# A change to a kernel

A Trainium2 kernel in Tile for eight cores. Each change is traced through the code before it is run; then its result is given, and at the end why.

## The inputs

From the reference program:

~~~python
D_MODEL = 1024
BATCH = 1
SEQ = 2048
DEPTH = 1
DEC_BATCH = 1
DEC_SEQ = 512
PAST_LEN = 128
HEAD_DIM = 64
A_HEADS = 8
A_WIDTH = A_HEADS * HEAD_DIM
B_HEADS = 4
B_QK_WIDTH = 2 * B_HEADS * HEAD_DIM
B_WIDTH = B_HEADS * 2 * HEAD_DIM
D_MIX = A_WIDTH + B_WIDTH
IN_SPLITS = (A_WIDTH, A_WIDTH, A_WIDTH, A_WIDTH, B_QK_WIDTH, B_QK_WIDTH, B_WIDTH, B_WIDTH)
D_IN_PROJ = A_WIDTH * 4 + B_QK_WIDTH * 2 + B_WIDTH * 2
DILATED_PATTERNS = ((128, 1), (512, 4), (2048, 16))
BAND_BLOCK = 64
DENSE_Q_BLOCK = 128
ROPE_THETA = 500000.0
ROPE_DIM = HEAD_DIM // 4
NORM_EPS = 1e-6
MASK_VALUE = -1e30
kernel_name = "hybrid_dilated_diff_encoder"
_drawn_inputs = setup_float32
def setup_float32(seed: int = 0) -> dict:
    key = jax.random.key(0)
    ks = jax.random.split(key, 16)
    f32 = jnp.float32
    return {
        "x_prompt": jax.random.normal(ks[0], (BATCH, SEQ, D_MODEL), f32),
        "x_sample": jax.random.normal(ks[1], (DEC_BATCH, DEC_SEQ, D_MODEL), f32),
        "c_prompt": jax.random.normal(ks[2], (BATCH, D_MODEL), f32),
        "c_sample": jax.random.normal(ks[3], (DEC_BATCH, D_MODEL), f32),
        "w_in": jax.random.normal(ks[4], (DEPTH, D_MODEL, D_IN_PROJ), f32) * D_MODEL ** -0.5,
        "w_out": jax.random.normal(ks[5], (DEPTH, D_MIX, D_MODEL), f32) * D_MIX ** -0.5,
        "g_pre": 1.0 + 0.02 * jax.random.normal(ks[6], (DEPTH, D_MODEL), f32),
        "g_post": 1.0 + 0.02 * jax.random.normal(ks[7], (DEPTH, D_MODEL), f32),
        "w_ada": jax.random.normal(ks[8], (DEPTH, D_MODEL, 3 * D_MODEL), f32) * (0.5 * D_MODEL ** -0.5),
        "b_ada": 0.01 * jax.random.normal(ks[9], (DEPTH, 3 * D_MODEL), f32),
        "lam_q1": 0.1 * jax.random.normal(ks[10], (DEPTH, HEAD_DIM), f32),
        "lam_k1": 0.1 * jax.random.normal(ks[11], (DEPTH, HEAD_DIM), f32),
        "lam_q2": 0.1 * jax.random.normal(ks[12], (DEPTH, HEAD_DIM), f32),
        "lam_k2": 0.1 * jax.random.normal(ks[13], (DEPTH, HEAD_DIM), f32),
        "g_sub": 1.0 + 0.02 * jax.random.normal(ks[14], (DEPTH, 2 * HEAD_DIM), f32),
    }
def setup_float32(seed=0):
    import zlib
    import numpy as np
    out = dict(_drawn_inputs(seed))
    spreads = {}
    factors = {'g_pre': 6.734,
     'g_post': 8.0,
     'b_ada': 3.918,
     'lam_q1': 8.0,
     'lam_q2': 3.569,
     'g_sub': 8.0}
    for name, (base, spread) in spreads.items():
        noise = np.random.default_rng([zlib.crc32(name.encode()), seed]).standard_normal(out[name].shape)
        drawn = base * np.exp(spread * noise) if base else spread * noise
        out[name] = __import__('jax').numpy.asarray(drawn.astype(out[name].dtype))
    for name, factor in factors.items():
        out[name] = (out[name] * factor).astype(out[name].dtype)
    return out
def setup_inputs():
    return {k: jnp.asarray(v).astype(jnp.bfloat16) for k, v in setup_float32(0).items()}
~~~

## The kernel

This version passes the check below. Parts that the changes do not touch are left out, as marked.

~~~python
import math
import numpy as np
import concourse.bass as bass
import concourse.tile as tile
from concourse import mybir
F32 = mybir.dt.float32
BF = mybir.dt.bfloat16
HF = mybir.dt.float16
ALU = mybir.AluOpType
ACT = mybir.ActivationFunctionType
AX = mybir.AxisListType
GROUP = [list(range(8))]
D = 1024
# ... lines 14 to 19 left out
SCALE = 0.125
# ... lines 21 to 43 left out
def _masks():
# ... lines 45 to 50 left out
    band = np.abs(c - n) <= 64
    same = (c - n) % 4 == 0
    m[:, 256:384] = np.where(band, 0.0, NEG)
    m[:, 384:512] = np.where(band | same, 0.0, NEG)
    m[:, 512:640] = band.astype(np.float32) + same.astype(np.float32)
    for j in (640, 896):
        m[:, j:j + 128] = np.where(n >= c, 0.0, NEG)
# ... lines 58 to 68 stand in the diff
        t = 0.0
        for d in u.get("deps", ()):
# ... lines 71 to 91 stand in the diff
                self.slots[tag].remove(min(self.slots[tag]))
# ... lines 93 to 109 stand in the diff
def kernel(tc, ins, outs):
    nc = tc.nc
    V, S, G, T, Y = nc.vector, nc.scalar, nc.gpsimd, nc.tensor, nc.sync
    lam_init = 0.8 - 0.6 * math.exp(0.0)
    import contextlib
    with contextlib.ExitStack() as st:
        P1 = st.enter_context(tc.tile_pool(name="const", bufs=1))
        W2 = st.enter_context(tc.tile_pool(name="work", bufs=2))
        PB = st.enter_context(tc.tile_pool(name="psb", bufs=2, space=bass.MemoryType.PSUM))
        PX = st.enter_context(tc.tile_pool(name="psx", bufs=2, space=bass.MemoryType.PSUM))
        PS = st.enter_context(tc.tile_pool(name="pss", bufs=2, space=bass.MemoryType.PSUM))
# ... lines 121 to 123 left out
        DR = st.enter_context(tc.tile_pool(name="dr", bufs=1, space=bass.MemoryType.DRAM))
        st.enter_context(nc.allow_non_contiguous_dma(reason="small strided loads"))
# ... lines 126 to 136 left out
        S.dma_start(crow[0:8, :], ins["c_prompt"][0].rearrange("(k p) -> k p", p=128))
        S.dma_start(crow[8:16, :], ins["c_sample"][0].rearrange("(k p) -> k p", p=128))
        wada = PE_.tile([128, 8, 384], BF, name="wada", tag="wh")
        Y.dma_start(wada[:], ins["w_ada"][0].rearrange("(k p) c -> p k c", p=128))
        xo = PE_.tile([128, 3, D], BF, name="xo", tag="xv")
# ... lines 142 to 180 left out
        def open_block(n, shared):
            nonlocal cc
            cc = block.enter_context(tc.collective(replica_groups=GROUP, sems=n, shared_outs=shared))
            sems[:] = list(cc.sems)
        open_block(6, [modall[:], hb_f, ha_f, vr_f, recv0[:]])
        def send(out_t, in_t, **pattern):
            rs, c = sems.pop(0), cc
# ... lines 188 to 209 left out
        def own_norm(j):
# ... lines 211 to 217 left out
            pt = PX.tile([128, 8, 128], HF, name="pt", tag="ex") if j == 1 else PB.tile([128, 8, 128], HF, name="pt", tag="big")
# ... lines 219 to 272 left out
        got_a = send(ha_f, hTa[:].rearrange("p k t -> p (k t)"), repeat="R p f -> S p R f")
        V.tensor_scalar(gs8[:], gsT[:], 0.5 * (1.0 - lam_init), None, op0=ALU.mult)
        V.tensor_tensor(lt[:], lamv[:, 0::2, :], lamv[:, 1::2, :], op=ALU.mult)
        V.tensor_reduce(l2[:], lt[:], axis=AX.X, op=ALU.add)
        S.activation(l2[:], l2[:], ACT.Exp)
        V.tensor_tensor(nlam[:], l2[:, 1:2], l2[:, 0:1], op=ALU.subtract)
        V.tensor_scalar(nlam[:], nlam[:], -lam_init, None, op0=ALU.add)
# ... lines 280 to 284 left out
        lowQB = P1.tile([128, 2560], HF, name="lowQB")
# ... lines 286 to 295 left out
        G.memset(lowQB[64:128, :], 0.0)
# ... lines 297 to 300 left out
        Y.dma_start(vd[PO + 2048 + 256:SO, :], zer[0:64, 0, :])
        Y.dma_start(vd[SO + 512:PADDED, :], zer[0:64, 0, :])
        vsd = DR.tile([512, 129], BF, name="vsd")
        vBs = P1.tile([128, 4, 129], BF, name="vBs")
        got_b()
        got_a()
        od = Order(big=2, ex=2, sm=2, PT=2, qk=3, pe=6, fin=1)
# ... lines 308 to 313 stand in the diff
                for n in range(2):
                    def emit(j=j, n=n):
                        r = rows[j]
                        ht, off, sq = dst[j]
                        pv = PB.tile([128, 512], F32, name="pv", tag="big")
                        for k in range(8):
                            T.matmul(pv[0:r], ht[:, k, off:off + r], wv[:, k, 512 * n:512 * n + 512],
                                     start=(k == 0), stop=(k == 7))
                        if n == 0:
                            S.copy(vsend[0:r, :, j, 0:64], pv[0:r].rearrange("p (h e) -> p h e", h=8))
                        else:
                            vb = pv[0:r].rearrange("p (h e) -> p h e", h=4)
                            V.tensor_copy(vsend[0:r, 0::2, j, 65:193], vb)
                            S.copy(vsend[0:r, 1::2, j, 65:193], vb)
                    yield unit(emit, [("PE", 2.1), ("A", .5)] if n == 0 else [("PE", 2.1), ("V", .6), ("A", .5)],
                               deps=["hTa" if j == 1 else "hTb", "wv%d" % n], slot="big",
                               sets={"vown": 0.0} if (j, n) == (1, 1) else {})
            def emit():
                send(vr_f, vsend[:].rearrange("p r t f -> p r (t f)"), rearrange="R P S F -> S P R F")()
            yield unit(emit, [("P", .1)], deps=["vown"], sets={"vrecv": 9.0})
        hS = PE_.tile([128, 8, 512], HF, name="hS", tag="wh")
        def th_hs():
            def emit():
                for k in range(0, 8, 2):
                    V.tensor_copy(hS[:, k:k + 2, :].rearrange("p k (r t) -> p k r t", r=8),
                                  hallb[:, :, k:k + 2, 128:192].rearrange("p r k t -> p k r t"))
            yield unit(emit, [("V", 1.4)], deps=["hallb"], sets={"hS": 0.0})
        qks = {}
        def th_mm():
            for g in (4, 0, 1, 2, 3):
                for h in range(2):
                    def emit(g=g, h=h):
                        if h == 0:
                            qks[g] = WE.tile([128, 4, 256], HF, name="qk", bufs=3)
                        pp = PX.tile([128, 2, 256], F32, name="pp", tag="ex")
                        for v in range(2):
                            u = 2 * h + v
                            for k in range(8):
                                hh = hS[:, k, 128 * u:128 * u + 128] if g == 4 else \
                                    (hallb if g < 2 else halla)[:, (4 * g + u) % 8, k, 0:128]
                                T.matmul(pp[:, v, :], hh, wq[:, k, :], start=(k == 0), stop=(k == 7))
                        S.copy(qks[g][:, 2 * h:2 * h + 2, :], pp[:])
                    yield unit(emit, [("PE", 2.1), ("A", .5)], slot="ex", hold=[("qk", "qk%d" % g)] if h == 0 else [],
                               deps=["wq", "hS" if g == 4 else ("hallb" if g < 2 else "halla")],
                               sets={"mm%d" % g: 0.0} if h else {})
        def th_tr():
            for g in (4, 0, 1, 2, 3):
# ... lines 361 to 371 left out
                def trans(a, g=g):
# ... lines 373 to 392 left out
                    cp = V.tensor_copy if a == 0 else S.copy
                    cp(q_lo, src(lo, False))
                    S.copy(k_up, src(up, plain))
                    for o_, i_, p_ in ((q_up, q_lo, False), (k_lo, k_up, plain)):
                        if g < 4 and not p_:
                            for hh in range(2):
                                Y.dma_start(o_[:, hh], i_[:, hh])
                        else:
                            Y.dma_start(o_, i_)
                yield unit(lambda g=g, trans=trans: trans(1), [("PE", .6), ("A", .5), ("A", .5), ("Y", 1.6)], slot="sm",
                           deps=["rope%d" % g], sets={"B%d" % g: 4.5})
                yield unit(lambda g=g, trans=trans: trans(0), [("PE", .6), ("V", .35), ("A", .5), ("Y", 2.4)], slot="sm",
                           deps=["rope%d" % g], drop=["qk%d" % g], sets={"A%d" % g: 4.5, "tr%d" % g: 0.0})
        def th_values():
            def emit():
                for t in range(2):
                    for h in range(2):
                        c = PO + 1024 * t + 512 * h
                        Y.dma_start(vd[c:c + 512, :].rearrange("(r i) d -> i r d", i=64),
                                    vrecv[64 * h:64 * h + 64, :, t, 0:65])
                Y.dma_start(vd[SO:SO + 512, :].rearrange("(r i) d -> i r d", i=64), vrecv[0:64, :, 2, 0:65])
                Y.dma_start(vsd[:, :].rearrange("(r i) d -> i r d", i=64), vrecv[0:64, :, 2, 65:194])
            yield unit(emit, [("Y", 3.5)], deps=["vrecv", "tr3"], sets={"vd": 2.5})
        wg = P1.tile([128, 8, D], BF, name="wg", tag="wgv")
        GT = P1.tile([128, 8, 320], BF, name="GT")
        wo_box = []
        def th_gates():
            def emit():
                S.dma_start(wg[:, :, 0:512], w_r[:, :, 1536:2048])
# ... lines 422 to 438 stand in the diff
                wo_box.append(wo)
                Y.dma_start(wo[:], ins["w_out"][0].rearrange("(k p) c -> p k c", p=128))
            yield unit(emit, [("Y", .6)], deps=["G"], sets={"wo": 9.0})
        def cols(base, start, n, step):
            a = base + start
            return slice(a, a + (n - 1) * step + 1, step)
        def qtiles(seq):
            groups = []
            if seq == 0:
                for b0 in range(0, 16, 4):
                    groups.append(("W", [dict(L=16, b=b, r=0, dil=1, mi=b) for b in range(b0, b0 + 4)]))
                for r in range(4):
                    groups.append(("W", [dict(L=4, b=b, r=r, dil=4, mi=16 + 4 * r + b) for b in range(4)]))
                for r0 in range(0, 16, 4):
                    groups.append(("F", [dict(r=r, dil=16, mi=32 + r) for r in range(r0, r0 + 4)]))
            else:
                groups.append(("W", [dict(L=4, b=b, r=0, dil=1, mi=b) for b in range(4)]))
                groups.append(("H", [dict(r=r, dil=4, mi=4 + r) for r in range(4)]))
            return groups
        QO = (0, 2048)
        KO = (PO, SO)
        def qsel(tl, seq, kind, d):
            b = d.get("b", 0)
            return tl[:, cols(QO[seq], d["r"] + 128 * b * d["dil"], 128, d["dil"])]
        def ksel(tl, seq, kind, d, start, n):
            return tl[:, cols(KO[seq], d["r"] + start * d["dil"], n, d["dil"])]
        mAs = [P1.tile([128, 48], HF, name="mA0"), P1.tile([128, 8], HF, name="mA1")]
        def span(kind, d):
            lo, hi = 0, 256 if kind == "W" else 128
            if kind == "W":
# ... lines 469 to 478 stand in the diff
                half, o = i % 2, (i // 2) * w
# ... lines 480 to 485 stand in the diff
                half, o = i % 2, (i // 2) * w
                jk = W2.tile([128, 256], BF, name="jk")
                V.tensor_tensor_reduce(out=jk[:, lo:hi], in0=pm[:, half, o + lo:o + hi], in1=mask[:, lo:hi],
                                       scale=1.0, scalar=-3e38, op0=ALU.add, op1=ALU.max,
# ... lines 490 to 497 stand in the diff
            x = {}
            def one():
                x["pr"] = pr = PB.tile([n, 2, 512], F32, name="pr", tag="big")
                for u in range(4):
                    T.matmul(pr[:, 0, 128 * u:128 * u + 128], m[:, u:4 * n:4], nidf[:], start=True, stop=True)
                for r in range(4):
                    T.matmul(pr[:, 1, r::4], m[:, 4 * n + n * r:4 * n + n * r + n], nidf[:], start=True, stop=True)
                if seq == 0:
                    x["p2"] = p2 = PS.tile([n, 512], F32, name="pr2", tag="sm")
                    for i in range(32):
                        T.matmul(p2[:, 16 * i:16 * i + 16], nidf[:, i::32], m[:, 32:48], start=True, stop=True)
                with tc.high_priority():
                    if seq == 0:
                        mm1 = P1.tile([n, 512], F32, name="mm1")
                        V.tensor_copy(mm1[:], pr[:, 0, :])
                        V.tensor_tensor(mm1[:], mm1[:], pr[:, 1, :], op=ALU.min)
# ... lines 514 to 516 left out
                    else:
                        V.tensor_copy(lowQA[64:65, 2048:2560], pr[:, 0, :])
                        V.tensor_tensor(lowQA[64:65, 2048:2560], lowQA[64:65, 2048:2560], pr[:, 1, :], op=ALU.min)
            if seq == 0:
                yield unit(one, [("PE", 1.5), ("V", 1.8), ("Y", .6)], slot="big", hold=[("sm", "mxsm")], drop=["mxsm"],
                           sets={"mrowA0": 2.5})
            else:
                yield unit(one, [("PE", .6), ("V", 1.2)], slot="big", sets={"mrowA1": 0.0})
        ngs = [P1.tile([128, 4], HF, name="ng%d" % a) for a in range(5)]
        mxs = [P1.tile([128, 4, 2], F32, name="mx%d" % a) for a in range(4)]
# ... lines 527 to 549 stand in the diff
            yield unit(emit, [("V", .1)], sets={"ng%d" % a: 0.0})
            def emit():
# ... lines 552 to 559 stand in the diff
            yield from max_units(0, 0)
            yield from max_fin(4)
            yield from dil_units(1, g1, ["A4"])
            od.ev["dm1"] = od.free["V"]
            yield from max_units(0, 1)
            yield from max_fin(0)
            yield from dil_units(0, g0, ["A0", "A1", "A2", "A3"])
            od.ev["dm0"] = od.free["V"]
            for a in (1, 2, 3):
                yield from max_units(a, 0)
                yield from max_units(a, 1)
                yield from max_fin(a)
        def th_dil_fin(seq, dep):
            for u in dil_fin(seq):
                u.setdefault("deps", []).append(dep)
                yield u
        od.add(th_vown(), -1.0)
        od.add(th_hs())
        od.add(th_mm(), 0.3)
        od.add(th_tr())
        od.add(th_max(), 0.1)
        od.add(th_dil_fin(1, "dm1"))
        od.add(th_dil_fin(0, "dm0"))
# ... lines 583 to 589 stand in the diff
        WE3 = st.enter_context(tc.tile_pool(name="pework", bufs=6, reuse_waits="tile"))
        WO = st.enter_context(tc.tile_pool(name="owork", bufs=2, reuse_waits="tile"))
        WL = st.enter_context(tc.tile_pool(name="latework", bufs=2, reuse_waits="tile"))
        vd1 = PL.tile([128, 17, 65], BF, name="vd1")
        vd4 = PL.tile([128, 5, 4, 65], BF, name="vd4")
        vd16 = PL.tile([128, 16, 65], BF, name="vd16")
        vs1 = PL.tile([128, 5, 65], BF, name="vs1")
        vs4 = PL.tile([128, 4, 65], BF, name="vs4")
        gg = PL.tile([128, 2, 1152], F32, name="gg")
        xr = PL.tile([128, 3, D], BF, name="xr")
        def th_late():
            def emit():
                Y.dma_start(vd1[:], vd[PO - 64:PO - 64 + 17 * 128, :].rearrange("(c p) d -> p c d", p=128))
                Y.dma_start(vd4[:].rearrange("p c r d -> p c (r d)"),
                            vd[0:2560, :].rearrange("(c i r) d -> i c (r d)", c=5, r=4))
                Y.dma_start(vd16[:].rearrange("p r d -> p (r d)"), vd[PO:PO + 2048, :].rearrange("(j r) d -> j (r d)", r=16))
                Y.dma_start(vs1[:], vd[SO - 64:SO - 64 + 5 * 128, :].rearrange("(c p) d -> p c d", p=128))
                Y.dma_start(vs4[:].rearrange("p r d -> p (r d)"), vd[SO:SO + 512, :].rearrange("(j r) d -> j (r d)", r=4))
                Y.dma_start(vBs[:], vsd[:, :].rearrange("(c p) d -> p c d", p=128))
            yield unit(emit, [("Y", 3.0)], deps=["vd"], sets={"vlate": 4.0, "vBs": 4.0})
            def emit():
                for i, (r, sq) in enumerate(((slice(0, 128), 0), (slice(0, 64), 0), (slice(64, 128), 1))):
                    n = r.stop - r.start
                    s = min(i, 1)
                    g3 = gd[:, :].rearrange("(r s b) f -> s r (b f)", s=2, b=3)[sq, 5:8, :]
                    Y.dma_start(gg[r, s, :].rearrange("p (r x) -> p r x", r=3), g3.unsqueeze(0).to_broadcast([n, 3, 384]))
                for j, p, c in ((0, 0, 0), (0, 64, 1), (1, 0, 2), (1, 64, 4), (2, 0, 3)):
                    Y.dma_start(xr[p:p + 64, j, :], xrow(c))
            yield unit(emit, [("Y", 5.0)], deps=["mrowA0", "wo"], sets={"ggl": 7.0})
            def emit():
                for s in range(2):
                    G.tensor_tensor(gg[:, s, 128:], gg[:, s, 128:], gpost[:], op=ALU.mult)
            yield unit(emit, [("P", 4.1)], deps=["ggl"], sets={"gg": 0.0})
        send4 = PL.tile([64, 8, 192], HF, name="send4")
        sends = [tl[0:64, 0:1536].rearrange("p (r f) -> p r f", r=8) for tl in (upQA, upKA, upQB, upKB)] + [send4[:]]
        recvs = [recv0[0:64], recv0[64:128], recv1[0:64], recv2[:], recv1[64:128]]
        def scores(blocks, mask):
            pm = PX.tile([128, 512], F32, name="px", tag="ex")
            pe = WE3.tile([128, 512], BF, name="pe")
# ... lines 629 to 636 stand in the diff
                seq = 1 if a == 4 else 0
                q0 = 512 * a
                jobs = []
                pieces = []
                for dil in (1, 4):
                    if seq and dil == 4:
                        break
                    for i in range(4):
                        if i % 2 == 0:
                            bl, jb = [], []
                        b, r = (4 * a + i, 0) if dil == 1 else (a, i)
                        if seq:
                            b, r = i, 0
                        qs = lowQA[:, cols(q0, 128 * i if dil == 1 else i, 128, dil)]
                        for u in range(2):
                            o = 256 * (i % 2) + 128 * u
                            s0 = 128 * b - 64 + 128 * u
                            bl.append((lowKA[:, cols(KO[seq], r + s0 * dil, 128, dil)], qs, o, 128))
                            vt = vs1[:, b + u, :] if seq else (vd1[:, b + u, :] if dil == 1 else vd4[:, b + u, r, :])
                            oc = slice(128 * i, 128 * i + 128) if dil == 1 else slice(i, 512, 4)
                            jb.append((vt, o, 128, oc))
                        if i % 2:
                            pieces.append((bl, mK, jb, False))
                bl, jb = [], []
                for r in range(4 if seq else 16):
                    if seq:
                        bl.append((lowKA[:, cols(KO[1], r, 128, 4)], lowQA[:, cols(q0, r, 128, 4)], 128 * r, 128))
                        jb.append((vs4[:, r, :], 128 * r, 128, slice(r, 512, 4)))
                    else:
                        bl.append((lowKA[:, cols(KO[0], r, 128, 16)], lowQA[:, cols(q0, r, 32, 16)], 32 * r, 32))
                        jb.append((vd16[:, r, :], 32 * r, 32, slice(r, 512, 16)))
                mask = mH.unsqueeze(1).to_broadcast([128, 4, 128]) if seq else \
# ... lines 669 to 701 stand in the diff
                seq = 1 if a == 4 else 0
                c0 = 512 * a
# ... lines 704 to 718 stand in the diff
            for a in order:
                seq = 1 if a == 4 else 0
# ... lines 721 to 738 stand in the diff
        def th_x(order):
            for i, a in enumerate(order):
                def emit(i=i, a=a):
                    if i == 2:
                        block.close()
                        ogs.extend(WO.tile([128, 8, D], BF, name="o%d" % j, tag="o") for j in range(2))
                        open_block(5, [recv1[:], recv2[:], ogs[0][:], ogs[1][:]])
                    send(recvs[a], sends[a], rearrange="R P S F -> S P R F")()
                yield unit(emit, [("P", .3)], deps=["AV%d" % a, "D%d" % a], sets={"recv%d" % a: 5.0})
        GCOL = ((128, 192), (0, 256), (64,))
        def th_fin(j, deps):
# ... lines 750 to 752 left out
            def emit():
                x["y"] = y = WF.tile([128, D], BF, name="y")
                G.tensor_copy(y[0:r, 0:512].rearrange("p (h e) -> p h e", h=8), rv[0:r, :, 0:64])
                x["dd"] = dd = WF.tile([128, 4, 128], F32, name="dd")
                V.scalar_tensor_tensor(dd[0:r], rv[0:r, 1::2, 64:192], nlam[0:r], rv[0:r, 0::2, 64:192],
                                       op0=ALU.mult, op1=ALU.add)
                x["sv"] = sv = W2.tile([128, 4], F32, name="sv")
                junk = W2.tile([128, D], BF, name="junk", tag="junk")
                for h in range(4):
                    S.activation(junk[0:r, 0:128], dd[0:r, h, :], ACT.Square, accum_out=sv[0:r, h:h + 1])
                V.tensor_scalar(sv[0:r], sv[0:r], 1.0 / 128, EPS, op0=ALU.mult, op1=ALU.add)
                G.tensor_tensor(sv[0:r], sv[0:r], mhalf[0:r], op=ALU.pow)
            yield unit(emit, [("V", .7), ("A", 1.3), ("V", .1), ("P", 1.0)], deps=deps, hold=[("fin", "fin%d" % j)], sets={"f%d" % j: 0.0})
            def emit():
                V.tensor_tensor(x["y"][0:r, 512:1024].rearrange("p (h e) -> p h e", h=4), x["dd"][0:r],
                                x["sv"][0:r].unsqueeze(2).to_broadcast([r, 4, 128]), op=ALU.mult)
            yield unit(emit, [("V", .65)], deps=["f%d" % j], sets={"fy%d" % j: 0.0})
            def emit():
                x["yT"] = yT = WF.tile([128, 8, 128], BF, name="yT")
                pt = PS.tile([128, 8, 128], BF, name="pty", tag="sm")
                for k in range(8):
                    T.transpose(pt[:, k, 0:r], x["y"][0:r, 128 * k:128 * k + 128], idb[0:r, 0:r])
                for i, c in enumerate(GCOL[j]):
                    V.tensor_tensor(yT[:, :, 64 * i:64 * i + 64], pt[:, :, 64 * i:64 * i + 64], GT[:, :, c:c + 64], op=ALU.mult)
            yield unit(emit, [("PE", .6), ("V", .7)], slot="sm", deps=["fy%d" % j, "G"], sets={"fT%d" % j: 0.0})
            def emit():
# ... lines 779 to 784 left out
                else:
                    pg = PB.tile([128, 2, 512], F32, name="pgo", tag="big")
                    pgs = [pg[0:r, n, :] for n in range(2)]
                for n in range(2):
# ... lines 789 to 791 left out
                    S.activation(junk[0:r, 512 * n:512 * n + 512], pgs[n], ACT.Square, scale=1.0 / 32, accum_out=ss[0:r, n:n + 1])
                    V.tensor_tensor(tt[0:r, n, :], pgs[n], gg[0:r, min(j, 1), 128 + 512 * n:640 + 512 * n], op=ALU.mult)
                V.tensor_scalar(ss[0:r, 0:1], ss[0:r, 0:1], ss[0:r, 1:2], EPS, op0=ALU.add, op1=ALU.add)
                G.tensor_tensor(ss[0:r, 0:1], ss[0:r, 0:1], mhalf[0:r, 0:1], op=ALU.pow)
                V.scalar_tensor_tensor(ot[0:r], tt[0:r].rearrange("p a b -> p (a b)"), ss[0:r, 0:1], xr[0:r, j, :], op0=ALU.mult, op1=ALU.add)
            yield unit(emit, [("PE", 4.2), ("A", .6), ("V", .9), ("P", .6), ("V", 1.2)], hold=[("big", "pg%d" % j)] if j < 2 else [], drop=["fin%d" % j] + (["pg%d" % j] if j < 2 else []),
                       deps=["fT%d" % j, "wo", "gg"], sets={"fo%d" % j: 0.0})
            def emit():
                o0, ot = outs[0][0], x["ot"]
                if j == 2:
                    block.close()
                    o2 = WO.tile([64, 8, D], BF, name="o2", tag="o")
                    open_block(1, [o2[:]])
                    send(o2[:], ot[0:r], repeat="R p f -> S p R f")()
                    Y.dma_start(o0[1536:2048, :].rearrange("(r i) d -> i r d", r=8), o2[:])
                    return
                o = ogs[j]
                send(o[:], ot[:], repeat="R p f -> S p R f")()
                for h, d in enumerate((0, 512) if j == 0 else (1024, None)):
                    dst_ = outs[1][0] if d is None else o0[d:d + 512, :]
                    Y.dma_start(dst_.rearrange("(r i) d -> i r d", r=8), o[64 * h:64 * h + 64])
            yield unit(emit, [("P", .3), ("Y", 1.0)], deps=["fo%d" % j], sets={"out%d" % j: 15.0})
        order = (0, 1, 4, 2, 3)
        od.add(th_late())
        od.add(th_exp(order), 0.1)
        od.add(th_av(order), 0.2)
        od.add(th_dil(order), 0.0)
        od.add(th_x(order))
        od.add(th_fin(0, ["recv0", "recv1"]), 0.0)
# ... lines 821 to 823 stand in the diff
~~~

## The check

Each version is built for the chip and then run in the instruction-level simulator with its race detector on. The run must end, and the outputs must be finite and agree with the reference within bounds. A version can fail by a data race, a semaphore race, a deadlock, NaN or inf, wrong values, a read of memory that it has not written, or a refusal by the build. The simulator fills memory that was never written with NaN and refuses most reads of bytes that still belong to an earlier tile. Tile gives a tile its slot at its first write; tiles of one tag take their slots in the order in which the code first writes them, while other ready work may be reordered; a deadlock over slots is found when the kernel is built.

## Change 1, to the kernel above

~~~diff
--- before.py
+++ after.py
@@ -58,11 +58,12 @@
         m[:, j + 128:j + 256] = np.where(n <= c, 0.0, NEG)
     return m.astype(ml_dtypes.bfloat16)
 class Order:
+    GAP = 0.12
     def __init__(self, **slots):
         self.free = dict.fromkeys(("PE", "A", "V", "P", "Y"), 0.0)
         self.ev, self.held = {}, {}
         self.slots = {k: [0.0] * n for k, n in slots.items()}
-        self.threads = []
+        self.threads, self.pending = [], []
     def add(self, gen, pen=0.0):
         self.threads.append([pen, gen, next(gen, None)])
     def start(self, u):
@@ -71,21 +72,47 @@
             if d not in self.ev:
                 return None
             t = max(t, self.ev[d])
+        need = {}
         for tag in [u.get("slot")] + [a[0] for a in u.get("hold", ())]:
             if tag:
-                if not self.slots[tag]:
-                    return None
-                t = max(t, min(self.slots[tag]))
-        return max(t, self.free[u["st"][0][0]])
+                need[tag] = need.get(tag, 0) + 1
+        for tag, n in need.items():
+            if len(self.slots[tag]) < n:
+                return None
+            t = max(t, sorted(self.slots[tag])[n - 1])
+        return max(t, self.free[u["st"][0][0][0]])
+    def part(self, u, i, t):
+        u["emit"][i]()
+        for e, d in u["st"][i]:
+            t = max(t, self.free[e]) + d
+            self.free[e] = t
+            t += self.GAP
+        if i + 1 < len(u["emit"]):
+            self.pending.append((t, u, i + 1))
+            return
+        if u.get("slot"):
+            self.slots[u["slot"]].append(t)
+        for name in u.get("drop", ()):
+            self.slots[self.held.pop(name)].append(t)
+        for name, lat in u.get("sets", {}).items():
+            self.ev[name] = max(self.ev.get(name, 0.0), t + lat)
     def run(self, until=None):
-        while self.threads and not (until and until()):
+        while (self.threads or self.pending) and not (until and until()):
             best = None
+            for p in self.pending:
+                t = max(p[0], self.free[p[1]["st"][p[2]][0][0]])
+                if best is None or t - 0.3 < best[0]:
+                    best = (t - 0.3, t, p, None)
             for th in self.threads:
                 t = self.start(th[2])
                 if t is not None and (best is None or t + th[0] < best[0]):
-                    best = (t + th[0], t, th)
+                    best = (t + th[0], t, None, th)
             assert best, [th[2].get("deps") for th in self.threads]
-            _, t, th = best
+            _, t, p, th = best
+            if p:
+                self.pending.remove(p)
+                self.part(p[1], p[2], t)
+                continue
             u = th[2]
             tag = u.get("slot")
             if tag:
@@ -93,17 +120,7 @@
             for tg, name in u.get("hold", ()):
                 self.slots[tg].remove(min(self.slots[tg]))
                 self.held[name] = tg
-            u["emit"]()
-            for e, d in u["st"]:
-                t = max(t, self.free[e]) + d
-                self.free[e] = t
-                t += 0.08
-            if tag:
-                self.slots[tag].append(t)
-            for name in u.get("drop", ()):
-                self.slots[self.held.pop(name)].append(t)
-            for name, lat in u.get("sets", {}).items():
-                self.ev[name] = max(self.ev.get(name, 0.0), t + lat)
+            self.part(u, 0, t)
             th[2] = next(th[1], None)
             if th[2] is None:
                 self.threads.remove(th)
@@ -308,6 +325,8 @@
         od.free.update(PE=15.0, A=17.0, V=18.5, P=30.0, Y=19.0)
         od.ev.update(hTb=17.2, hTa=18.5, wv0=11.0, wv1=17.5, hallb=27.0, halla=36.0, wq=27.0, zero=0.0)
         def unit(emit, st, **kw):
+            if not isinstance(emit, list):
+                emit, st = [emit], [st]
             return dict(emit=emit, st=st, **kw)
         def th_vown():
             for j in (0, 2, 1):
@@ -422,17 +441,21 @@
                 S.dma_start(wg[:, :, 512:1024], w_r[:, :, 3584:4096])
             yield unit(emit, [("A", 1.2)], deps=["vown"], sets={"wg": 9.0})
             for f in range(8):
-                def emit(f=f):
+                x = {}
+                def emit(f=f, x=x):
                     pg = PS.tile([128, 320], F32, name="pg", tag="sm")
                     for k in range(8):
                         T.matmul(pg[:, 0:128], wg[:, k, 128 * f:128 * f + 128], hTa[:, k, :], start=(k == 0), stop=(k == 7))
                     for k in range(8):
                         T.matmul(pg[:, 128:320], wg[:, k, 128 * f:128 * f + 128], hTb[:, k, :], start=(k == 0), stop=(k == 7))
+                    x["pg"] = pg
+                def emit2(f=f, x=x):
+                    pg = x["pg"]
                     th = W2.tile([128, 320], F32, name="th")
                     S.activation(th[:], pg[:], ACT.Tanh, scale=0.5)
                     V.scalar_tensor_tensor(GT[:, f, :], th[:], 1.0, pg[:], op0=ALU.add, op1=ALU.mult)
                     G.tensor_scalar(GT[:, f, :], GT[:, f, :], gs8[:] if f >= 4 else 0.5, None, op0=ALU.mult)
-                yield unit(emit, [("PE", 1.35), ("A", .35), ("V", .4), ("P", 1.0)], deps=["wg"], slot="sm",
+                yield unit([emit, emit2], [[("PE", 1.4)], [("A", .32), ("V", .4), ("P", 1.0)]], deps=["wg"], slot="sm",
                            sets={"G": 0.0} if f == 7 else {})
             def emit():
                 wo = P1.tile([128, 8, D], BF, name="wo", tag="wgv")
@@ -469,10 +492,9 @@
                 lo = 64 if d["b"] == 0 else 0
                 hi = 192 if d["b"] == d["L"] - 1 else 256
             return lo, hi
-        def dil_max_group(seq, kind, grp):
+        def dil_max_group(seq, kind, grp, x):
             w = 256 if kind == "W" else 128
-            m = mAs[seq]
-            pm = PB.tile([128, 2, 512], F32, name="pm", tag="big")
+            x["pm"] = pm = PB.tile([128, 2, 512], F32, name="pm", tag="big")
             for i, d in enumerate(grp):
                 lo, hi = span(kind, d)
                 start = 128 * d["b"] - 64 if kind == "W" else 0
@@ -480,6 +502,9 @@
                 q, k = (upQA[64:128], upKA[64:128]) if half else (lowQA[0:64], lowKA[0:64])
                 T.matmul(pm[:, half, o + lo:o + hi], qsel(q, seq, kind, d),
                          ksel(k, seq, kind, d, start + lo, hi - lo), start=True, stop=True)
+        def dil_max_red(seq, kind, grp, x):
+            w = 256 if kind == "W" else 128
+            m, pm = mAs[seq], x["pm"]
             mask = {"W": mW, "F": mF, "H": mH}[kind]
             for i, d in enumerate(grp):
                 lo, hi = span(kind, d)
@@ -490,8 +515,10 @@
                                        accum_out=m[:, d["mi"]:d["mi"] + 1])
         def dil_units(seq, groups, deps):
             for kind, grp in groups:
-                yield unit(lambda kind=kind, grp=grp: dil_max_group(seq, kind, grp),
-                           [("PE", .5), ("V", 1.35 if kind == "W" else .9)], deps=deps, slot="big")
+                x = {}
+                yield unit([lambda kind=kind, grp=grp, x=x: dil_max_group(seq, kind, grp, x),
+                            lambda kind=kind, grp=grp, x=x: dil_max_red(seq, kind, grp, x)],
+                           [[("PE", .62)], [("V", 1.4 if kind == "W" else .95)]], deps=deps, slot="big")
         def dil_fin(seq):
             n = 4 if seq == 0 else 1
             m = mAs[seq]
@@ -527,23 +554,30 @@
         def max_units(a, hh):
             c0 = 512 * a
             for u in range(0, 4, 2 if a == 4 else 1):
-                def emit(u=u):
+                x = {}
+                def emit2(u=u, x=x):
+                    pm = x["pm"]
+                    if a == 4:
+                        V.tensor_reduce(ngs[a][:, u:u + 2], pm[:], axis=AX.X, op=ALU.max, negate=True)
+                    else:
+                        V.tensor_reduce(mxs[a][:, u, hh:hh + 1], pm[:].rearrange("p a b -> p (a b)"), axis=AX.X, op=ALU.max)
+                def emit(u=u, x=x):
                     q = slice(c0 + 128 * u, c0 + 128 * u + 128)
                     pm = PB.tile([128, 2, 512], F32, name="pm", tag="big")
+                    x["pm"] = pm
                     if a == 4:
                         q2 = slice(c0 + 128 * u + 128, c0 + 128 * u + 256)
                         T.matmul(pm[:, 0, :], lowQB[0:64, q], lowKB[0:64, 2048:2560], start=True, stop=True)
                         T.matmul(pm[:, 1, :], upQB[64:128, q2], upKB[64:128, 2048:2560], start=True, stop=True)
-                        V.tensor_reduce(ngs[a][:, u:u + 2], pm[:], axis=AX.X, op=ALU.max, negate=True)
                     else:
                         k = 1024 * hh
                         T.matmul(pm[:, 0, :], lowQB[0:64, q], lowKB[0:64, k:k + 512], start=True, stop=True)
                         T.matmul(pm[:, 1, :], upQB[64:128, q], upKB[64:128, k + 512:k + 1024], start=True, stop=True)
-                        V.tensor_reduce(mxs[a][:, u, hh:hh + 1], pm[:].rearrange("p a b -> p (a b)"), axis=AX.X, op=ALU.max)
                 deps = ["B4"] if a == 4 else ["B%d" % g for g in range(2 * max(hh, a // 2) + 2)]
-                yield unit(emit, [("PE", .45), ("V", 1.13)], deps=deps, slot="big")
+                yield unit([emit, emit2], [[("PE", .62)], [("V", 1.13)]], deps=deps, slot="big")
         def max_fin(a):
             c0 = 512 * a
+            x = {}
             def emit():
                 if a < 4:
                     V.tensor_reduce(ngs[a][:], mxs[a][:], axis=AX.X, op=ALU.max, negate=True)
@@ -552,8 +586,10 @@
                 pr = PS.tile([1, 512], HF, name="prb", tag="sm")
                 for u in range(4):
                     T.transpose(pr[:, 128 * u:128 * u + 128], ngs[a][:, u:u + 1], idh[:])
-                S.copy(lowQB[64:65, c0:c0 + 512], pr[:])
-            yield unit(emit, [("PE", .6), ("A", .5)], deps=["ng%d" % a], slot="sm", sets={"mrowB%d" % a: 0.0})
+                x["pr"] = pr
+            def emit2():
+                S.copy(lowQB[64:65, c0:c0 + 512], x["pr"][:])
+            yield unit([emit, emit2], [[("PE", .3)], [("A", .48)]], deps=["ng%d" % a], slot="sm", sets={"mrowB%d" % a: 0.0})
         def th_max():
             g0, g1 = qtiles(0), qtiles(1)
             yield from max_units(4, 0)
@@ -583,7 +619,6 @@
         od.add(th_values())
         od.add(th_gates(), 0.4)
         od.run(until=lambda: "B3" in od.ev and "A3" in od.ev)
-        start.close()
         early.close()
         PL = st.enter_context(tc.tile_pool(name="late", bufs=1, reuse_waits="tile"))
         WF = st.enter_context(tc.tile_pool(name="fin", bufs=1, reuse_waits="tile"))
@@ -629,8 +664,7 @@
             T.matmul(pm[:], idb[:], mask, start=True, stop=False, skip_group_check=True)
             for k, q, o, n in blocks:
                 T.matmul(pm[:, o:o + n], k, q, start=False, stop=True, skip_group_check=True)
-            S.activation(pe[:], pm[:], ACT.Exp, scale=SCALE)
-            return pe
+            return pm, pe
         AFTER = {0: [], 1: ["E10"], 4: ["E11"], 2: ["E20"], 3: ["E21"]}
         def th_dil(order):
             for a in order:
@@ -669,33 +703,42 @@
                     mF[:, 32 * a:32 * a + 32].unsqueeze(1).to_broadcast([128, 16, 32])
                 pieces.append((bl, mask, jb, seq == 1))
                 for i, (bl, mask, jb, count) in enumerate(pieces):
-                    def emit(bl=bl, mask=mask, jb=jb, count=count):
-                        pe = scores(bl, mask)
+                    x = {}
+                    def emit(bl=bl, mask=mask, x=x):
+                        x["s"] = scores(bl, mask)
+                    def emit2(jb=jb, count=count, x=x, jobs=jobs):
+                        pm, pe = x["s"]
+                        S.activation(pe[:], pm[:], ACT.Exp, scale=SCALE)
                         if count:
                             pv = pe[:].rearrange("p (a n) -> p a n", n=128)
                             V.tensor_tensor(pv, pv, cH.unsqueeze(1).to_broadcast([128, 4, 128]), op=ALU.mult)
                         jobs.extend((pe,) + j for j in jb)
-                    yield unit(emit, [("PE", .6), ("A", .52)] + ([("V", .35)] if count else []), slot="ex",
+                    yield unit([emit, emit2], [[("PE", .62)], [("A", .48)] + ([("V", .35)] if count else [])], slot="ex",
                                hold=[("pe", "pe%d_%d" % (a, i))], deps=["mrowA%d" % seq] + AFTER[a], sets={"P%d_%d" % (a, i): 0.0})
                 box = {}
                 def emit():
                     po = PS.tile([65, 512], F32, name="po", tag="sm")
                     for i, (p, vt, o, n, oc) in enumerate(jobs):
                         T.matmul(po[:, oc], vt, p[:, o:o + n], start=(i == 0), stop=(i == len(jobs) - 1), skip_group_check=True)
+                    box["po"] = po
+                def emit2(box=box):
                     box["ob"] = PL.tile([65, 512], F32, name="ob")
-                    S.copy(box["ob"][:], po[:])
-                yield unit(emit, [("PE", 1.6), ("A", .5)], slot="sm", deps=["vlate"] + ["P%d_%d" % (a, i) for i in range(len(pieces))],
+                    S.copy(box["ob"][:], box["po"][:])
+                yield unit([emit, emit2], [[("PE", 1.4)], [("A", .5)]], slot="sm", deps=["vlate"] + ["P%d_%d" % (a, i) for i in range(len(pieces))],
                            drop=["pe%d_%d" % (a, i) for i in range(len(pieces))], sets={"ob%d" % a: 0.0})
                 def emit():
                     pt = PS.tile([128, 4, 65], F32, name="pot", tag="sm")
                     for u in range(4):
                         T.transpose(pt[:, u, :], box["ob"][:, 128 * u:128 * u + 128], idf[0:65, 0:65])
+                    box["pt"] = pt
+                def emit2(a=a, box=box):
+                    pt = box["pt"]
                     rc = W2.tile([128, 4, 1], F32, name="rc4")
                     V.reciprocal(rc[:], pt[:, :, 64:65])
                     for h in range(2):
                         r = slice(64 * h, 64 * h + 64)
                         V.tensor_tensor(sends[a][:, h::2, 0:64], pt[r, :, 0:64], rc[r].to_broadcast([64, 4, 64]), op=ALU.mult)
-                yield unit(emit, [("PE", .35), ("V", .8)], slot="sm", deps=["ob%d" % a], sets={"D%d" % a: 0.0})
+                yield unit([emit, emit2], [[("PE", .3)], [("V", .8)]], slot="sm", deps=["ob%d" % a], sets={"D%d" % a: 0.0})
         pts_ = {}
         def th_exp(order):
             for a in order:
@@ -704,15 +747,17 @@
                 k0, nk = (2048, 4) if seq else (0, 16)
                 for e in range(2):
                     for kk in range(0, nk, 2):
-                        def emit(e=e, kk=kk):
+                        x = {}
+                        def emit2(a=a, e=e, kk=kk, x=x):
+                            S.activation(pts_[a, e][:, kk:kk + 2, :], x["pm"][:], ACT.Exp, scale=SCALE)
+                        def emit(e=e, kk=kk, x=x):
                             if kk == 0:
                                 pts_[a, e] = WL.tile([128, 16, 256], BF, name="PT")
-                            pm = PX.tile([128, 2, 256], F32, name="px", tag="ex")
+                            pm = x["pm"] = PX.tile([128, 2, 256], F32, name="px", tag="ex")
                             for u in range(2):
                                 T.matmul(pm[:, u, :], lowKB[:, k0 + 128 * (kk + u):k0 + 128 * (kk + u) + 128],
                                          lowQB[:, c0 + 256 * e:c0 + 256 * e + 256], start=True, stop=True)
-                            S.activation(pts_[a, e][:, kk:kk + 2, :], pm[:], ACT.Exp, scale=SCALE)
-                        yield unit(emit, [("PE", .27), ("A", .52)], slot="ex", deps=["mrowB%d" % a],
+                        yield unit([emit, emit2], [[("PE", .27)], [("A", .48)]], slot="ex", deps=["mrowB%d" % a],
                                    hold=[("PT", "PT%d%d" % (a, e))] if kk == 0 else [],
                                    sets={"E%d%d" % (a, e): 0.0} if kk == nk - 2 else {})
         def th_av(order):
@@ -721,18 +766,20 @@
                 nk = 4 if seq else 16
                 for e in range(2):
                     for v in range(2):
-                        def emit(e=e, v=v):
-                            u = 2 * e + v
-                            po = PS.tile([128, 129], F32, name="pob", tag="sm")
+                        x = {}
+                        def emit2(a=a, e=e, v=v, x=x):
+                            u, po = 2 * e + v, x["po"]
+                            rc = W2.tile([128, 1], F32, name="rc")
+                            V.reciprocal(rc[:], po[:, 128:129])
+                            V.tensor_scalar(sends[a][:, 2 * u, 64:192], po[0:64, 0:128], rc[0:64, :], None, op0=ALU.mult)
+                            V.tensor_scalar(sends[a][:, 2 * u + 1, 64:192], po[64:128, 0:128], rc[64:128, :], None, op0=ALU.mult)
+                        def emit(e=e, v=v, x=x):
+                            po = x["po"] = PS.tile([128, 129], F32, name="pob", tag="sm")
                             for kk in range(nk):
                                 vt = vBs[:, kk, :] if seq else vrecv[:, kk % 8, kk // 8, 65:194]
                                 T.matmul(po[:], pts_[a, e][:, kk, 128 * v:128 * v + 128], vt,
                                          start=(kk == 0), stop=(kk == nk - 1))
-                            rc = W2.tile([128, 1], F32, name="rc")
-                            V.reciprocal(rc[:], po[:, 128:129])
-                            V.tensor_scalar(sends[a][:, 2 * u, 64:192], po[0:64, 0:128], rc[0:64, :], None, op0=ALU.mult)
-                            V.tensor_scalar(sends[a][:, 2 * u + 1, 64:192], po[64:128, 0:128], rc[64:128, :], None, op0=ALU.mult)
-                        yield unit(emit, [("PE", .068 * nk), ("V", .7)], slot="sm",
+                        yield unit([emit, emit2], [[("PE", .068 * nk)], [("V", .85)]], slot="sm",
                                    deps=["E%d%d" % (a, e), "vBs" if seq else "vrecv"], drop=["PT%d%d" % (a, e)] if v else [],
                                    sets={"AV%d" % a: 0.0} if e and v else {})
         ogs = []
@@ -821,3 +868,4 @@
         od.add(th_fin(1, ["recv2", "recv4"]), 0.0)
         od.add(th_fin(2, ["recv3"]), 0.5)
         od.run()
+        start.close()
~~~

### Trace

1. The hunks in diff order.
 - `Order`: adds `GAP`, `pending`, a per-tag count `need`, and `part`, which emits one piece of a unit and queues the next.
 - `unit`: wraps a single emit into lists.
 - Gates: the PE piece is split from the A/V/P piece (tag `sm`).
 - Dilated maxima: matmuls are split from the V reductions (tag `big`).
 - `max_units`: same split; `max_fin`: transposes are split from the copy to `lowQB[64:65]`.
 - `start.close()` moves from before `early.close()` to after the last `od.run()`.
 - `scores`, `th_dil`, `th_exp`, `th_av`: PE pieces are split from their consumers (tags `ex`, `sm`, `pe`, `PT`).

2. PSUM slots. Question: can a third tile of a tag be written before the first tile's reader is emitted? `run` removes one entry from `slots[tag]` at piece 0, and `part` returns early at `self.pending.append((t, u, i + 1))`, so `self.slots[u["slot"]].append(t)` happens only after the last piece. With `big=2`, units 1 and 2 take both entries. Unit 3 meets `len(self.slots[tag]) < n` and yields None until a reduction is emitted. Middle and last units obey the same count, so every reader precedes the reuse in code order and the wait points backwards. No slot cycle arises here.

3. `need` for a unit with both slot and hold. `dil_fin(0)` has `slot="big"` and hold `sm`: one of each, both returned at its only piece. `sorted(...)[n - 1]` with n = 1 equals the old `min`. `self.free[u["st"][0][0][0]]` takes piece 0, stage 0, engine name, which fits the nested list.

4. Closures. A generator advances right after piece 0, so piece 1 runs with later loop values. Gates bind `f` and `x`; both dilated lambdas bind `kind`, `grp`, `x`; `max_units` binds `u`, `x`, with `a`, `hh` fixed per generator; `th_dil` binds `jb`, `count`, `x`, `jobs`, then `box`, then `a` and `box`; `th_exp` and `th_av` bind `a`, `e`, `kk` or `v`, and `x`. In `max_fin`, `x` is local to that call. Unbound names such as `c0`, `k0`, `seq`, `nk` in the first pieces are used before the generator moves.

5. Order among pending pieces on one engine. The key is `max(p[0], free) - 0.3` under a strict `<`. Earlier PE pieces have smaller `p[0]`, and ties keep list order, so exp pieces kk = 0, 2, ..., 14 leave in order. `E%d%d` is set by the last, after all sixteen column tiles of `PT` are written. The same holds for `AV%d`, and for `G` at f = 7, so `wo` (tag `wgv`) is loaded after all gate matmuls.

6. `PT` and `pe`. Both tiles are created at piece 0 and first written by `S.activation` at piece 1, in FIFO order. `PT` holds two entries, and `drop` for v = 1 comes after the reading matmuls. `pe` is dropped after the `po` unit, whose deps are all the `P` events set after `jobs.extend`. The `ob` tile is written by `emit2` of the next a only after the thread has emitted the previous `pot` transposes.

7. Events set outside a unit: `od.ev["dm1"] = od.free["V"]`. It now runs when the last dilated unit has emitted only its matmuls. Can `dil_fin(1)` read `m` before the last reductions? Take the V-bound steady state with V free at T before group k-1's reduction and T+0.95 or T+1.4 after it. Piece 0 of the last group starts at T+0.12 and ends on PE at T+0.74. For a W group the pending key is max(0.86, 1.4) - 0.3 = T+1.1, while `dil_fin` needs `dm1` = T+1.4 or later. The pending piece goes first. Only extra V work emitted in between could reverse it, since `dm1` does not move with V; the margin is a few tenths.

8. `max_fin`: `yield unit(emit, [("V", .1)], sets={"ng%d" % a: 0.0})` has no deps. It reads all of `mxs[a]`, whose column u = 3, hh = 1 is written by a piece that may still be pending. The key of this unit is free V + 0.1; the pending key is max(PE end + 0.12, free V) - 0.3. It overtakes only when PE end exceeds free V by more than 0.28. For a = 4 the reductions write `ngs[4]` directly, and `max_units(0, 0)` comes between.

9. Numbers for a = 0 to 3. V-bound: u = 3 starts at T+0.12, PE ends at T+0.74, V is free at T+1.13. Pending key T+0.83, `ng` key T+1.23: right order. If PE was busy until T+0.8 or later with a 1.4 matmul unit, PE ends past T+1.42 and the order reverses, unless the intervening V work moved V forward. A gate in that place emits its A/V piece first and lifts V to about T+1.97, which restores the order. `max_units` has penalty .1 and wins a tie with exp, so its usual wait is one .27 exp unit: PE end about T+1.0, still safe. A `po` unit (1.4) just before u = 3, hh = 1 remains a bad case. The full model order cannot be run by hand.

10. Correction to a possible mild reading of step 8: Tile orders accesses from code order, so an overtaken write would become a later write and the reduce would take unwritten columns, NaN in the simulator. It is not merely a late maximum.

11. `start.close()`. What `start` holds stands in left-out lines. The printed lines do not show whether it is memory or a scheduling context; no verdict rests on it.

12. The first `run` may stop with pending pieces, and `early.close()` follows. Those pieces touch `pm`, `pg`, `GT`, `mxs`, `ngs`, `mAs`, `lowQB` and W2 scratch. The tiles whose allocation is printed come from PB, PS, P1 and W2, none from PE_ or WE. PE writes and V/A reads remain tied by tile tracking, so bank order is kept.

13. Operands are unchanged in shape, dtype and engine; no added SBUF tile appears.

14. Weighing: the splits bind their names and keep slots. The riskiest access is the `ng` reduce of `mxs[a]`, closed only by the `t - 0.3` preference and V usually being ahead of PE; a coincidence of a long PE unit would give NaN. The likelier forecast is that the model's order never reverses the pair and the version passes, with real doubt.

Verdict before the run: it passes the check (chance of passing: 57 in 100).

### Result

The version read memory that it had not written, or went out of bounds.

~~~text
concourse.bass_interp.WorkerFailure: Worker process crashed during simulation: 1 (exit code 1), 2 (exit code 1), 3 (exit code 1), 4 (exit code 1), 5 (exit code 1), 6 (exit code 1), 7 (exit code 1), 8 (exit code 1)
Worker 1 raised RuntimeError: Attempt to read data for sbuf tensor mx2_347 (id: 73) accessed memory that's partially uninitialized
(The other workers' errors are in this exception's `raised`, and on stderr.)
~~~

## Trying a fix

Step 8 found it, step 10 its effect: mx2_347 is `mxs[2]`, so in `max_fin(2)` the `ng2` unit overtook a pending reduction. The unit must wait for the last reduction's event. Step 7's `dm0` and `dm1` and a = 4's `ngs[4]` share the slip; both are mended.

~~~diff
--- before.py
+++ after.py
@@ -519,5 +519,6 @@
                 yield unit([lambda kind=kind, grp=grp, x=x: dil_max_group(seq, kind, grp, x),
                             lambda kind=kind, grp=grp, x=x: dil_max_red(seq, kind, grp, x)],
-                           [[("PE", .62)], [("V", 1.4 if kind == "W" else .95)]], deps=deps, slot="big")
+                           [[("PE", .62)], [("V", 1.4 if kind == "W" else .95)]], deps=deps, slot="big",
+                           sets={"dm%d" % seq: 0.0} if grp is groups[-1][1] else {})
         def dil_fin(seq):
             n = 4 if seq == 0 else 1
@@ -575,5 +576,6 @@
                         T.matmul(pm[:, 1, :], upQB[64:128, q], upKB[64:128, k + 512:k + 1024], start=True, stop=True)
                 deps = ["B4"] if a == 4 else ["B%d" % g for g in range(2 * max(hh, a // 2) + 2)]
-                yield unit([emit, emit2], [[("PE", .62)], [("V", 1.13)]], deps=deps, slot="big")
+                yield unit([emit, emit2], [[("PE", .62)], [("V", 1.13)]], deps=deps, slot="big",
+                           sets={"mx%d%d" % (a, hh): 0.0} if u == (2 if a == 4 else 3) else {})
         def max_fin(a):
             c0 = 512 * a
@@ -582,5 +584,5 @@
                 if a < 4:
                     V.tensor_reduce(ngs[a][:], mxs[a][:], axis=AX.X, op=ALU.max, negate=True)
-            yield unit(emit, [("V", .1)], sets={"ng%d" % a: 0.0})
+            yield unit(emit, [("V", .1)], deps=["mx%d%d" % (a, 0 if a == 4 else 1)], sets={"ng%d" % a: 0.0})
             def emit():
                 pr = PS.tile([1, 512], HF, name="prb", tag="sm")
@@ -597,9 +599,7 @@
             yield from max_fin(4)
             yield from dil_units(1, g1, ["A4"])
-            od.ev["dm1"] = od.free["V"]
             yield from max_units(0, 1)
             yield from max_fin(0)
             yield from dil_units(0, g0, ["A0", "A1", "A2", "A3"])
-            od.ev["dm0"] = od.free["V"]
             for a in (1, 2, 3):
                 yield from max_units(a, 0)
~~~

Pending V pieces leave in the order in which their matmuls were emitted, so the event of the last one means that every maximum is already in code order before its reader. A blocked thread cannot stop the planner, because the piece it waits for is itself in `pending`. The emission order changes a little, and the moved `start.close()` or a race could still show a second fault that the first one hid; a pass is likely. Chance of passing: 85 in 100.

The patched version passed the check.

The pass confirms the cure: `ng2` now names an event set only after the last reduction. The `ngs[4]` and `dm0`/`dm1` hunks were not tested alone, and the patched version was not run on a chip. The try was wrong that `ngs[4]` shares the slip. Between its reductions and `max_fin(4)` lie the four units of `max_units(0, 0)`, and each takes a `big` slot that is returned only after a reduction. With `big=2` and V pieces leaving in order, both reductions of a = 4 are emitted before the matmuls of the second of these units, so that hunk only names an order that the slot count already held. "the piece it waits for is itself in `pending`" holds for `max_fin`; the `dil_fin` units can wait before that piece is emitted. All the splits stay; only the early start of these readers is given up.

## Why change 1 failed

The deciding rule comes from the code: a piece's place in emission order is chosen by model time unless `deps` or slot counts hold back the other unit. Before the change one `emit` held matmuls and reduction, so both preceded the generator's next unit.

A chip would be harmed too: the reduce consumes whatever bytes lie there, and the true maximum lands after. How large the output error would be is not run.

The trace in hindsight. Steps 8 and 10 had the mechanism, the threshold and the read of unwritten columns; steps 9 and 14 dismissed it on an estimated schedule. Steps 10 and 14 expected NaN, whereas the simulator stopped at the read itself. Step 9 assumed a V-bound steady state and took "one .27 exp unit" as the usual wait.

`od.add(th_dil(order), 0.0)` has a lower penalty than `th_max` at 0.1, and its score piece costs .62 on PE. One of those started at T + 0.12, before u = 3, gives T + 0.12 + .62 + .62 = T + 1.36, only 0.05 short of the reversal at T + 1.41; one .27 exp unit more crosses it. The missing `deps`, with three late rounds a = 1, 2, 3 competing against `th_exp`, `th_dil` and `th_av`, showed that nothing enforced the order.

Step 7's closure for `od.ev["dm1"] = od.free["V"]` rested on margin as well. No run shows that reversal; the patched version sets `dm0` and `dm1` from the last dilated unit's reduction piece instead.

To carry over. When a scheduler's unit is split into pieces emitted later, check that an event, a slot count or the fixed order of pending pieces keeps every later access to a piece's output behind that piece. Generator order alone and favourable timing keys do not bind it.
